# A change to a kernel

A Trainium2 kernel in Tile for eight cores. Each change is traced through the code before it is run; then its result is given, and at the end why.

## The reference

~~~python
import math
import jax, jax.numpy as jnp
from jax import lax
import numpy as np
D_MODEL = 1024
BATCH = 1
SEQ = 2048
DEPTH = 1
CHUNK = 64
A_LEFT_CHUNKS = 8
A_BAND = (A_LEFT_CHUNKS + 1) * CHUNK
HEAD_DIM = 64
MIX_WIDTH = D_MODEL
A_HEADS = 8
A_WIDTH = A_HEADS * HEAD_DIM
B_HEADS = 4
B_WIDTH = B_HEADS * 2 * HEAD_DIM
A_MAX_REL = 128
A_REL_SIZE = 2 * A_MAX_REL + 1
T5_BUCKETS = 32
T5_MAX_DIST = 128
D_FF = 2816
CONV_WIDTH = 3
Q_BLOCK = 128
RMS_EPS = 1e-6
IN_COLS = 3 * A_WIDTH + 3 * B_WIDTH
kernel_name = "hybrid_chunked_diff_convffn_trunk"
def rmsnorm(x, g):
    xf = x.astype(jnp.float32)
    y = xf * lax.rsqrt(jnp.mean(xf * xf, axis=-1, keepdims=True) + RMS_EPS)
    return (y * g.astype(jnp.float32)).astype(x.dtype)
def t5_bucket(rel):
    nb = T5_BUCKETS // 2
    ret = jnp.where(rel > 0, nb, 0)
    n = jnp.abs(rel)
    max_exact = nb // 2
    is_small = n < max_exact
    nf = jnp.maximum(n, 1).astype(jnp.float32)
    large = max_exact + (jnp.log(nf / max_exact) / math.log(T5_MAX_DIST / max_exact)
                         * (nb - max_exact)).astype(jnp.int32)
    large = jnp.minimum(large, nb - 1)
    return ret + jnp.where(is_small, n, large)
def chunked_band_attention(q, k, v, rel_table):
    b, s, h, dh = q.shape
    nc = s // CHUNK
    qc = q.reshape(b, nc, CHUNK, h, dh)
    pad = ((0, 0), (A_LEFT_CHUNKS * CHUNK, 0), (0, 0), (0, 0))
    kp = jnp.pad(k, pad).reshape(b, nc + A_LEFT_CHUNKS, CHUNK, h, dh)
    vp = jnp.pad(v, pad).reshape(b, nc + A_LEFT_CHUNKS, CHUNK, h, dh)
    kb = jnp.concatenate([kp[:, j:j + nc] for j in range(A_LEFT_CHUNKS + 1)], axis=2)
    vb = jnp.concatenate([vp[:, j:j + nc] for j in range(A_LEFT_CHUNKS + 1)], axis=2)
    scores = jnp.einsum("bcqhd,bckhd->bhcqk", qc, kb).astype(jnp.float32) * (dh ** -0.5)
    qq = jnp.arange(CHUNK)[:, None]
    m = jnp.arange(A_BAND)[None, :]
    dist = A_LEFT_CHUNKS * CHUNK + qq - m
    idx = jnp.clip(dist, -A_MAX_REL, A_MAX_REL) + A_MAX_REL
    bias = rel_table[:, idx].astype(jnp.float32)
    kpos = (jnp.arange(nc)[:, None] - A_LEFT_CHUNKS) * CHUNK + jnp.arange(A_BAND)[None, :]
    valid = (kpos >= 0)[None, None, :, None, :]
    scores = jnp.where(valid, scores + bias[:, None], -jnp.inf)
    p = jax.nn.softmax(scores, axis=-1).astype(v.dtype)
    o = jnp.einsum("bhcqk,bckhd->bcqhd", p, vb)
    return o.reshape(b, s, h * dh)
def diff_attention(q, k, v, t5_table, lam, subln_g, lam_init):
    b, s = q.shape[0], q.shape[1]
    nblk = s // Q_BLOCK
    qblocks = q.reshape(b, nblk, Q_BLOCK, 2 * B_HEADS, HEAD_DIM).transpose(1, 0, 2, 3, 4)
    kpos = jnp.arange(s)
    kchunk = kpos // CHUNK
    def block(args):
        qblk, i = args
        qpos = i * Q_BLOCK + jnp.arange(Q_BLOCK)
        sc = jnp.einsum("bqhd,bkhd->bhqk", qblk, k).astype(jnp.float32) * (HEAD_DIM ** -0.5)
        bucket = t5_bucket(kpos[None, :] - qpos[:, None])
        bias = jnp.transpose(t5_table[bucket], (2, 0, 1)).astype(jnp.float32)
        allowed = kchunk[None, :] <= (qpos // CHUNK)[:, None]
        sc = jnp.where(allowed, sc + bias, -jnp.inf)
        p = jax.nn.softmax(sc, axis=-1).reshape(b, B_HEADS, 2, Q_BLOCK, s)
        w = p[:, :, 0] - lam * p[:, :, 1]
        return jnp.einsum("bhqk,bkhe->bqhe", w.astype(v.dtype), v)
    o = lax.map(block, (qblocks, jnp.arange(nblk)))
    o = o.transpose(1, 0, 2, 3, 4).reshape(b, s, B_HEADS, 2 * HEAD_DIM)
    o = rmsnorm(o, subln_g) * (1.0 - lam_init)
    return o.reshape(b, s, B_WIDTH)
def causal_dwconv(u, w, bias):
    s = u.shape[1]
    up = jnp.pad(u, ((0, 0), (CONV_WIDTH - 1, 0), (0, 0)))
    out = bias + up[:, 0:s] * w[0]
    for j in range(1, CONV_WIDTH):
        out = out + up[:, j:j + s] * w[j]
    return out
def setup_float32(seed: int = 0) -> dict:
    key = jax.random.key(0)
    ks = jax.random.split(key, 20)
    f32 = jnp.float32
    nrm = lambda k, shape, scale: (jax.random.normal(k, shape, f32) * scale)
    return {
        "x": nrm(ks[0], (BATCH, SEQ, D_MODEL), 1.0),
        "attn_norm_g": 1.0 + nrm(ks[1], (DEPTH, D_MODEL), 0.02),
        "w_in": nrm(ks[2], (DEPTH, D_MODEL, IN_COLS), D_MODEL ** -0.5),
        "a_rel_bias": nrm(ks[3], (DEPTH, A_HEADS, A_REL_SIZE), 0.2),
        "t5_bias": nrm(ks[4], (T5_BUCKETS, 2 * B_HEADS), 0.2),
        "lambda_q1": nrm(ks[5], (DEPTH, HEAD_DIM), 0.1),
        "lambda_k1": nrm(ks[6], (DEPTH, HEAD_DIM), 0.1),
        "lambda_q2": nrm(ks[7], (DEPTH, HEAD_DIM), 0.1),
        "lambda_k2": nrm(ks[8], (DEPTH, HEAD_DIM), 0.1),
        "subln_g": 1.0 + nrm(ks[9], (DEPTH, 2 * HEAD_DIM), 0.02),
        "w_out": nrm(ks[10], (DEPTH, MIX_WIDTH, D_MODEL), MIX_WIDTH ** -0.5),
        "ffn_norm_g": 1.0 + nrm(ks[11], (DEPTH, D_MODEL), 0.02),
        "w_up": nrm(ks[12], (DEPTH, D_MODEL, 2 * D_FF), D_MODEL ** -0.5),
        "conv_w": nrm(ks[13], (DEPTH, CONV_WIDTH, 2 * D_FF), CONV_WIDTH ** -0.5),
        "conv_b": nrm(ks[14], (DEPTH, 2 * D_FF), 0.02),
        "w_down": nrm(ks[15], (DEPTH, D_FF, D_MODEL), D_FF ** -0.5),
        "final_norm_g": 1.0 + nrm(ks[16], (D_MODEL,), 0.02),
    }
def reference_float32(x, attn_norm_g, w_in, a_rel_bias, t5_bias, lambda_q1, lambda_k1, lambda_q2,
              lambda_k2, subln_g, w_out, ffn_norm_g, w_up, conv_w, conv_b, w_down, final_norm_g):
    b, s, _ = x.shape
    for l in range(DEPTH):
        h = rmsnorm(x, attn_norm_g[l])
        proj = h @ w_in[l]
        qa, ka, va, qb, kb, vb = jnp.split(proj, 6, axis=-1)
        oa = chunked_band_attention(qa.reshape(b, s, A_HEADS, HEAD_DIM),
                                    ka.reshape(b, s, A_HEADS, HEAD_DIM),
                                    va.reshape(b, s, A_HEADS, HEAD_DIM),
                                    a_rel_bias[l])
        lam_init = 0.8 - 0.6 * math.exp(-0.3 * l)
        lam = (jnp.exp(jnp.sum(lambda_q1[l].astype(jnp.float32) * lambda_k1[l].astype(jnp.float32)))
               - jnp.exp(jnp.sum(lambda_q2[l].astype(jnp.float32) * lambda_k2[l].astype(jnp.float32)))
               + lam_init)
        ob = diff_attention(qb.reshape(b, s, 2 * B_HEADS, HEAD_DIM),
                            kb.reshape(b, s, 2 * B_HEADS, HEAD_DIM),
                            vb.reshape(b, s, B_HEADS, 2 * HEAD_DIM),
                            t5_bias, lam, subln_g[l], lam_init)
        x = x + jnp.concatenate([oa, ob], axis=-1) @ w_out[l]
        h = rmsnorm(x, ffn_norm_g[l])
        u = causal_dwconv(h @ w_up[l], conv_w[l], conv_b[l])
        gate, val = jnp.split(u, 2, axis=-1)
        x = x + (jax.nn.silu(gate) * val) @ w_down[l]
    return rmsnorm(x, final_norm_g)
_drawn_inputs = setup_float32
def setup_float32(seed=0):
    import zlib
    import numpy as np
    out = dict(_drawn_inputs(seed))
    spreads = {}
    factors = {'a_rel_bias': 6.279,
     'lambda_q1': 8.0,
     'lambda_k2': 2.745,
     'subln_g': 4.618,
     'ffn_norm_g': 4.076,
     'conv_b': 4.297,
     'final_norm_g': 2.86}
    for name, (base, spread) in spreads.items():
        noise = np.random.default_rng([zlib.crc32(name.encode()), seed]).standard_normal(out[name].shape)
        drawn = base * np.exp(spread * noise) if base else spread * noise
        out[name] = __import__('jax').numpy.asarray(drawn.astype(out[name].dtype))
    for name, factor in factors.items():
        out[name] = (out[name] * factor).astype(out[name].dtype)
    return out
def setup_inputs():
    return {k: jnp.asarray(v).astype(jnp.bfloat16) for k, v in setup_float32(0).items()}
def reference(**inputs):
    out = reference_float32(**{k: v.astype(jnp.float32) for k, v in inputs.items()})
    return jax.tree.map(lambda v: v.astype(jnp.bfloat16), out)
~~~

## The kernel

This version passes the check below. Parts that the changes do not touch are left out, as marked.

~~~python
import numpy as np
import concourse.bass as bass
from concourse import mybir
from concourse.masks import make_identity
from contextlib import ExitStack
BF = mybir.dt.bfloat16
F32 = mybir.dt.float32
I32 = mybir.dt.int32
AF = mybir.ActivationFunctionType
OP = mybir.AluOpType
ET = mybir.EngineType
AX = mybir.AxisListType
CORES = ("core_a", "core_b", "hbm")
ENGINES = [ET.PE, ET.Activation, ET.DVE, ET.Pool, ET.SP]
GROUPS = [list(range(8))]
S, D, DFF = 2048, 1024, 2816
NT = S // 128
EPS = 1e-6
STARTS = [(-90, 14), (-63, 13), (-45, 12), (-31, 11), (-22, 10), (-15, 9), (-11, 8), (-7, 7), (-6, 6), (-5, 5), (-4, 4), (-3, 3), (-2, 2), (-1, 1), (0, 0), (1, 17), (2, 18), (3, 19), (4, 20), (5, 21), (6, 22), (7, 23), (8, 24), (12, 25), (16, 26), (23, 27), (32, 28), (46, 29), (64, 30), (91, 31)]
N1 = 12
ND = 12
NORM2_MAX = 1.0
BIAS_MAX = 20.0
def t5_bucket_of_rel(rel):
    b = 15
    for lo, bb in STARTS:
        if rel >= lo:
            b = bb
    return b
def input_shard_spec():
    return {
        "a_rel_bias": (None, CORES, None),
        "t5_bias": (None, CORES),
    }
def kernel(tc, ins, outs):
# ... lines 36 to 47 left out
    with tc.manual_schedule(), tc.sbuf_pool(name="keep", bufs=1) as keep:
        flag = keep.tile([1, 1], I32, name="flag")
        emit(tc, ins, out, pid, onehot_d, par_d, flag, False)
        unsafe = nc.values_load(flag[0:1, 0:1], engines=ENGINES, min_val=0, max_val=1)
        with tc.If(unsafe > 0):
            emit(tc, ins, out, pid, onehot_d, par_d, flag, True)
def emit(tc, ins, out, pid, onehot_d, par_d, flag, safe):
    nc = tc.nc
    x = ins["x"][0]
    with ExitStack() as top:
        const = top.enter_context(tc.sbuf_pool(name="const", bufs=1))
        wpool = top.enter_context(tc.sbuf_pool(name="wpool", bufs=1))
        dram = top.enter_context(tc.tile_pool(name="dram", bufs=1, space=bass.MemoryType.DRAM))
        wup1 = wpool.tile([128, 8, 2, N1 * 128], BF, name="wup1")
        wupv = ins["w_up"][0].rearrange("(k p) (h c) -> k p h c", p=128, h=2)
        ident = const.tile([128, 128], BF, name="ident")
        identf = const.tile([128, 128], F32, name="identf")
        ones_bf = const.tile([128, 128], BF, name="ones_bf")
        onesf = const.tile([1, 128], F32, name="onesf")
        eps_t = const.tile([128, 1], F32, name="eps_t")
        colv = const.tile([128, 2, 128], F32, name="colv")
        gat = const.tile([128, 8], F32, name="gat")
        gfin = const.tile([128, D], BF, name="gfin")
        neglam = const.tile([128, 1], F32, name="neglam")
        par = const.tile([128, 2], F32, name="par")
        x2T = const.tile([128, 8, 2, 130], BF, name="x2T")
        h2T = const.tile([128, 8, 2, 130], BF, name="h2T")
        mhalf = const.tile([128, 4], F32, name="mhalf")
        nc.vector.memset(mhalf[:], -0.5)
        zcol = const.tile([128, 1], F32, name="zcol")
        att = ExitStack()
        ap_ = att.enter_context(tc.sbuf_pool(name="ap", bufs=1))
        wout = ap_.tile([128, 8, D], BF, name="wout")
        xown = ap_.tile([128, 8, 2, 130], BF, name="xown")
        OTf = [ap_.tile([128, 8, 260 + 4 * h], BF, name=f"OT{h}") for h in range(2)]
        OT = [o[:, :, 0:260].rearrange("p s (a q) -> p s a q", a=2) for o in OTf]
        Oin = [ap_.tile([128, 8, 260 + 4 * h], BF, name=f"Oin{h}") for h in range(2)]
        qs = ExitStack()
        qp = qs.enter_context(tc.sbuf_pool(name="qp", bufs=1))
        QT = qp.tile([128, S], BF, name="QT")
        KT = qp.tile([128, 2, S], BF, name="KT")
        V = qp.tile([128, NT, 194], BF, name="V")
        Est = qp.tile([128, 2, 256], BF, name="Est")
        n4 = qp.tile([128, NT, 4], F32, name="n4")
        bchk = qp.tile([128, 1], F32, name="bchk")
        pr = ExitStack()
        xp = pr.enter_context(tc.sbuf_pool(name="xp", bufs=1, side="right"))
        pss = ExitStack()
        ps = pss.enter_context(tc.psum_pool(name="ps", bufs=1))
        xT = xp.tile([128, 8, 2064], BF, name="xT")
        win = xp.tile([128, 8, 448], BF, name="win")
        rstd = xp.tile([128, NT], F32, name="rstd")
        ss = xp.tile([128, NT], F32, name="ss")
        sv = xp.tile([128, 2, 128], BF, name="sv")
        sva = xp.tile([8, 128], BF, name="sva")
        rows = xp.tile([128, 2, 384], BF, name="rows")
        rows_d = dram.tile([2, 128, 384], BF, name="rows_d")
        badd_d = dram.tile([2, 128, 384], F32, name="badd_d")
        wk = pr.enter_context(tc.sbuf_pool(name="wk", bufs=2, side="right"))
        oh = wk.tile([32, 384], F32, name="oh", bufs=1)
        nc.sync.dma_start(out=oh[:], in_=onehot_d[:])
        t5s = wk.tile([32, 1], BF, name="t5s", bufs=1)
        nc.sync.dma_start(out=t5s[:], in_=ins["t5_bias"][:, :])
        rel = wk.tile([128, 257], BF, name="rel", bufs=1)
        nc.sync.dma_start(out=rel[:], in_=ins["a_rel_bias"][0].to_broadcast([128, 257]))
        nc.scalar.preload_act_table_set("natural_log_exp_and_others")
        w3 = ins["w_in"][0].rearrange("(k p) (s c) -> p k s c", p=128, c=512)
# ... lines 115 to 121 left out
        for a_, b_ in zip(bounds, bounds[1:]):
            nc.sync.dma_start_transpose(xT[:, :, 16 + a_ : 16 + b_], x[a_:b_, :])
        nc.gpsimd.dma_start(out=sva[:], in_=ins["attn_norm_g"][0].rearrange("(t p) -> t p", p=128))
        make_identity(nc, ident[:])
        nc.vector.tensor_copy(identf[:], ident[:])
        nc.vector.memset(ones_bf[:], 1.0)
        nc.vector.memset(onesf[:], 1.0)
# ... lines 129 to 144 left out
        lv = wk.tile([128, 4, 64], BF, name="lv", bufs=1)
# ... lines 146 to 151 left out
        pga = ps.tile([128, 8], BF, name="pga", tag="w", bufs=5)
        nc.tensor.transpose(pga[:], sva[:], ident[0:8, 0:8])
        nc.vector.tensor_copy(gat[:], pga[:])
        def bias_strips():
            t5f = wk.tile([32, 128], F32, name="t5f", bufs=1)
            nc.vector.tensor_copy(t5f[:], t5s[:].to_broadcast([32, 128]))
            pw = ps.tile([128, 384], F32, name="pw", tag="w", bufs=5)
            nc.tensor.matmul(pw[:], lhsT=t5f[:], rhs=oh[:], start=True, stop=True)
            bd = wk.tile([128, 2, 384], F32, name="bd", bufs=1)
            far = wk.tile([128, 2], F32, name="far", bufs=1)
# ... lines 162 to 166 left out
            bmx = wk.tile([128, 1], F32, name="bmx", bufs=1)
            bmn = wk.tile([128, 1], F32, name="bmn", bufs=1)
# ... lines 169 to 171 left out
            nc.vector.scalar_tensor_tensor(bchk[:], bmn[:], -1.0, bmx[:], op0=OP.mult, op1=OP.max)
            nc.vector.tensor_scalar(bchk[:], bchk[:], NORM2_MAX / BIAS_MAX, None, op0=OP.mult)
            if safe:
                nc.sync.dma_start(out=badd_d[:].rearrange("a p b -> p a b"), in_=bd[:])
                return
            bdc = wk.tile([128, 2, 384], F32, name="bdc", bufs=1)
            nc.vector.tensor_scalar(bdc[:], bd[:], BIAS_MAX, None, op0=OP.min)
            nc.scalar.activation(rows[:], bdc[:], AF.Exp)
            nc.gpsimd.dma_start(out=rows_d[:].rearrange("a p b -> p a b"), in_=rows[:])
            for a in range(2):
                base = rows_d[a, :, 127:383]
                src = bass.AP(base.tensor, base.offset, [[383, 128], [1, 256]])
                nc.gpsimd.dma_start(out=Est[:, a, :], in_=src)
        def scale_win():
            for k in range(8):
                nc.vector.tensor_scalar(win[:, k, :], win[:, k, :], gat[:, k : k + 1], None, op0=OP.mult)
        def squares(p):
            xs = xT[:, :, 16 + p * 256 : 16 + (p + 1) * 256]
            xq = wk.tile([128, 8, 256], BF, name="xq", tag="xq", bufs=2)
            nc.scalar.activation(xq[:, 0:3, :], xs[:, 0:3, :], AF.Square)
            nc.vector.tensor_tensor(xq[:, 3:8, :], xs[:, 3:8, :], xs[:, 3:8, :], op=OP.mult)
            return xq
        def rms(p, xq):
            pr_ = ps.tile([128, 2], F32, name="pr", tag="w", bufs=5)
            for j in range(2):
                for k in range(8):
                    nc.tensor.matmul(
                        pr_[:, j : j + 1], lhsT=xq[:, k, j * 128 : (j + 1) * 128], rhs=ones_bf[:, 0:1],
                        start=j == 0 and k == 0, stop=k == 7, skip_group_check=True,
                    )
            sl = slice(p * 2, p * 2 + 2)
            nc.vector.tensor_scalar(ss[:, sl], pr_[:], 1.0 / D, EPS, op0=OP.mult, op1=OP.add)
            nc.gpsimd.tensor_tensor(rstd[:, sl], ss[:, sl], mhalf[:, 0:2], op=OP.pow)
        def proj_mm(t):
            pp = ps.tile([128, 448], F32, name="pp", tag="w", bufs=5)
            for k in range(8):
                nc.tensor.matmul(
                    pp[:], lhsT=xT[:, k, 16 + t * 128 : 16 + (t + 1) * 128], rhs=win[:, k, :],
                    start=k == 0, stop=k == 7,
                )
            qk = wk.tile([128, 256], BF, name="qk", tag="qk", bufs=3)
            nc.vector.tensor_scalar(qk[:], pp[:, 0:256], rstd[:, t : t + 1], None, op0=OP.mult)
            nc.scalar.activation(V[:, t, 1:193], pp[:, 256:448], AF.Copy, scale=rstd[:, t : t + 1])
            return qk
        def proj_tr(t, qk):
            pqk = ps.tile([128, 2, 128], BF, name="pqk", tag="w", bufs=5)
            for h in range(2):
                nc.tensor.transpose(pqk[:, h, :], qk[:, h * 128 : (h + 1) * 128], ident[:])
            cs = slice(t * 128, (t + 1) * 128)
            nc.vector.tensor_copy(QT[:, cs], pqk[:, 0, :])
            nc.vector.tensor_copy(KT[0:64, 0, cs], pqk[0:64, 1, :])
            nc.scalar.copy(KT[64:128, 1, cs], pqk[64:128, 1, :])
            qq = wk.tile([128, 256], F32, name="qq", tag="qq", bufs=2)
            nc.gpsimd.tensor_tensor(qq[:], qk[:], qk[:], op=OP.mult)
            return qq
        def norms(t, qq):
            nc.vector.reduce_sum(n4[:, t, :], qq[:].rearrange("p (a b) -> p a b", a=4), axis=AX.X)
        def guard():
            mx = wk.tile([128, 1], F32, name="mx", bufs=1)
            m1 = wk.tile([1, 1], F32, name="m1", bufs=1)
            def a():
                nc.vector.tensor_reduce(mx[:], n4[:].rearrange("p a b -> p (a b)"), axis=AX.X, op=OP.max)
                nc.vector.tensor_tensor(mx[:], mx[:], bchk[:], op=OP.max)
            def b():
                pm = ps.tile([1, 128], F32, name="pm", tag="w", bufs=5)
                nc.tensor.matmul(pm[:], lhsT=mx[:], rhs=identf[:], start=True, stop=True)
                nc.vector.tensor_reduce(m1[:], pm[:], axis=AX.X, op=OP.max)
                nc.vector.tensor_scalar(m1[:], m1[:], NORM2_MAX, None, op0=OP.is_gt)
                nc.vector.tensor_copy(OTf[1][0:1, :, 260:261], m1[:].unsqueeze(1).to_broadcast([1, 8, 1]))
            return a, b
        pps = qs.enter_context(tc.sbuf_pool(name="pps", bufs=8))
        def attention(g):
            acc = {}
            strips = [("A", kt, max(kt, 4 * g), min(kt + 4, 4 * g + 3)) for kt in range(max(0, 4 * g - 4), 4 * g + 4)]
            near = []
            for s_ in strips:
                near.append(s_)
                near.append(("B", s_[1], max(s_[1], 4 * g), 4 * g + 3))
            far = [("B", kt, 4 * g, 4 * g + 3) for kt in range(4 * g - 4)]
            diag, near = near[-8:], near[:-8]
            wide = far + near
            strips = []
            while diag or wide:
                if wide:
                    strips.append(wide.pop(0))
                if diag:
                    strips.append(diag.pop(0))
            last = {}
            for which, kt, t0, t1 in strips:
# ... lines 261 to 264 left out
            def score(n):
                which, kt, t0, t1 = strips[n]
                nq = (t1 - t0 + 1) * 128
                a = 0 if which == "A" else 1
                st = ps.tile([128, 512], F32, name="st", tag="w", bufs=5)
                nc.tensor.matmul(
                    st[:, :nq], lhsT=KT[:, a, kt * 128 : (kt + 1) * 128],
                    rhs=QT[:, t0 * 128 : (t1 + 1) * 128], start=True, stop=True,
                )
                pt = pps.tile([128, 512], BF, name="ptile", tag="ptile")
                nc.scalar.activation(pt[:, :nq], st[:, :nq], AF.Exp, scale=0.125)
                e0, e1 = max(t0, kt), min(t1, kt + 1)
                if e0 <= e1:
                    cs = slice((e0 - t0) * 128, (e1 - t0 + 1) * 128)
                    es = slice((e0 - kt) * 128, (e1 - kt + 1) * 128)
                    nc.vector.tensor_tensor(pt[:, cs], pt[:, cs], Est[:, a, es], op=OP.mult)
                if which == "A" and t1 == kt + 4:
                    c0 = (t1 - t0) * 128 + 64
                    nc.gpsimd.memset(pt[0:64, c0 : c0 + 64], 0.0)
                live[n] = pt
            def value(n):
                if not acc:
                    acc["A"] = ps.tile([128, 4, 65], F32, name="accA", tag="accA", bufs=1)
                    for i in range(2):
                        acc[i] = ps.tile([128, 2, 129], F32, name=f"accB{i}", tag=f"accB{i}", bufs=1)
                which, kt, t0, t1 = strips[n]
                pt = live.pop(n)
                for t in range(t0, t1 + 1):
                    blk = pt[:, (t - t0) * 128 : (t - t0 + 1) * 128]
                    i = t - 4 * g
                    if which == "A":
                        bank, dst, rhs = "A", acc["A"][:, i, :], V[:, kt, 0:65]
                    else:
                        bank, dst, rhs = i // 2, acc[i // 2][:, i % 2, :], V[:, kt, 65:194]
                    nc.tensor.matmul(
                        dst, lhsT=blk, rhs=rhs, start=bank not in started, stop=kt == last[which, t], skip_group_check=True
                    )
                    started.add(bank)
            ons = []
            def normalise():
                rb_ = pps.tile([128, 4, 1], F32, name="rcb", tag="rcb", bufs=2)
                r0 = pps.tile([128, 4, 1], F32, name="rc0", tag="rc0", bufs=2)
                ra = pps.tile([128, 4, 2], F32, name="rca", tag="rca", bufs=2)
                On = pps.tile([128, 4, 256], BF, name="On", tag="On", bufs=2)
# ... lines 309 to 311 left out
                for b in range(2):
                    nc.vector.tensor_tensor(
                        On[:, 2 * b : 2 * b + 2, 128:256], acc[b][:, :, 0:128],
                        rb_[:, 2 * b : 2 * b + 2, :].to_broadcast([128, 2, 128]), op=OP.mult,
                    )
                nc.vector.tensor_tensor(
# ... lines 318 to 327 left out
        def finish_tiles(On, t0, tag="w", bufs=5):
            h, s0 = t0 // 8, t0 % 8
            pO = ps.tile([128, 2, 2, 128], BF, name="pO", tag=tag, bufs=bufs)
# ... lines 331 to 341 left out
        def guarded(h):
            badd = pps.tile([128, 2, 256], F32, name="badd", tag="badd", bufs=1)
# ... lines 344 to 350 left out
            edge = pps.tile([128, 128], F32, name="edge", tag="edge", bufs=1)
            nc.vector.memset(edge[:], 0.0)
            nc.vector.memset(edge[0:64, 64:128], -1e30)
            for t in range(8 * h, 8 * h + 8):
                if t % 2 == 0:
                    On = pps.tile([128, 2, 256], BF, name="Ong", tag="Ong", bufs=1)
                for a in range(2):
                    first = max(0, t - 4) if a == 0 else 0
                    chunks = [(k0, min(k0 + 4, t + 1)) for k0 in range(first, t + 1, 4)]
                    def scores(k0, k1):
                        st = ps.tile([128, 512], F32, name="sg_", tag="accB1", bufs=1)
# ... lines 362 to 374 left out
                    mc = pps.tile([128, 4], F32, name="mc", tag="mc", bufs=2)
                    nm = pps.tile([128, 1], F32, name="nm", tag="nm", bufs=2)
# ... lines 377 to 381 left out
                    acc = ps.tile([128, 129], F32, name="accg", tag="accB0", bufs=1)
                    width = 65 if a == 0 else 129
                    v0 = 0 if a == 0 else 65
                    for k0, k1 in chunks:
                        n = (k1 - k0) * 128
                        st = scores(k0, k1)
                        pt = pps.tile([128, 512], BF, name="pg", tag="pg", bufs=1)
                        nc.scalar.activation(pt[:, :n], st[:, :n], AF.Exp, scale=0.125, bias=nm[:])
                        pT = ps.tile([128, 512], BF, name="pTg", tag="accA", bufs=1)
# ... lines 391 to 394 left out
                        pq = pps.tile([128, 512], BF, name="pqg", tag="pqg", bufs=1)
# ... lines 396 to 401 left out
                    rg = pps.tile([128, 1], F32, name="rg", tag="nm", bufs=2)
# ... lines 403 to 414 left out
        def send(h):
            oin = Oin[h]
            with tc.collective(replica_groups=GROUPS, shared_outs=[oin[:]], sems=1) as cc:
                inc = cc.remote_dma_broadcast_einops(
                    oin[:], OTf[h][:],
                    remote_sem=cc.sems[0], rearrange="R p S f -> S p R f",
                )
                cc.wait_inc(cc.sems[0], inc, acquire=[oin[:]])
            return oin
        def mix_units(h, oin, mp, ps, wtag, wbufs):
            mixT = mp.tile([128, 8, 130], BF, name="mixT", tag="mixT")
            ov = oin[:, :, 0:260].rearrange("p (q two) (a c) -> p q two a c", two=2, a=2)
            diff = mp.tile([128, 4, 130], F32, name="diff", tag="diff")
            sq = mp.tile([128, 4, 130], BF, name="sq", tag="sq")
            rs = mp.tile([128, 4, 130], F32, name="rs", tag="rs")
            sq2 = mp.tile([128, 8, 130], BF, name="sq2", tag="sq2")
            r2 = mp.tile([128, 130], F32, name="r2", tag="r2")
            def u0():
                nc.vector.scalar_tensor_tensor(
                    diff[:], ov[:, :, 1, 1, :], neglam[:], ov[:, :, 0, 1, :], op0=OP.mult, op1=OP.add
                )
                nc.scalar.activation(sq[:], diff[:], AF.Square)
                nc.vector.tensor_tensor(mixT[:, 0:4, :], ov[:, :, 0, 0, :], ov[:, :, 1, 0, :], op=OP.add)
            def u1(q):
                pS = ps.tile([128, 260], F32, name="pS", tag=wtag, bufs=wbufs)
                nc.tensor.matmul(
                    pS[:], lhsT=ones_bf[:], rhs=sq[:, 2 * q : 2 * q + 2, :].rearrange("p a b -> p (a b)"), start=True, stop=True
                )
                rq = rs[:, 2 * q : 2 * q + 2, :].rearrange("p a b -> p (a b)")
                nc.scalar.activation(rq, pS[:], AF.Ln, scale=1.0 / 128, bias=eps_t[:])
                nc.scalar.activation(rq, rq, AF.Exp, scale=-0.5)
                nc.vector.tensor_tensor(
                    mixT[:, 4 + 2 * q : 6 + 2 * q, :], diff[:, 2 * q : 2 * q + 2, :], rs[:, 2 * q : 2 * q + 2, :], op=OP.mult
                )
            def u2(m0):
                m1 = min(8, m0 + 3)
                px = ps.tile([128, 3, 130], F32, name="px", tag=wtag, bufs=wbufs)
                for m in range(m0, m1):
                    for k in range(8):
                        nc.tensor.matmul(
                            px[:, m - m0, :], lhsT=wout[:, k, m * 128 : (m + 1) * 128], rhs=mixT[:, k, :],
                            start=m == m0 and k == 0, stop=k == 7, skip_group_check=True,
                        )
                nc.vector.tensor_tensor(x2T[:, m0:m1, h, :], px[:, : m1 - m0, :], xown[:, m0:m1, h, :], op=OP.add)
                nc.scalar.activation(sq2[:, m0:m1, :], x2T[:, m0:m1, h, :], AF.Square)
            def u3():
                pst = ps.tile([128, 130], F32, name="pst", tag=wtag, bufs=wbufs)
                for m in range(8):
                    nc.tensor.matmul(pst[:], lhsT=ones_bf[:], rhs=sq2[:, m, :], start=m == 0, stop=m == 7)
                nc.scalar.activation(r2[:], pst[:], AF.Ln, scale=1.0 / D, bias=eps_t[:])
                nc.scalar.activation(r2[:], r2[:], AF.Exp, scale=-0.5)
            def u4():
                for m in range(8):
                    nc.vector.scalar_tensor_tensor(
                        h2T[:, m, h, :], x2T[:, m, h, :], colv[:, 0, 96 + m : 97 + m], r2[:], op0=OP.mult, op1=OP.mult
                    )
            return [u0, lambda: u1(0), lambda: u1(1), lambda: u2(0), lambda: u2(3), lambda: u2(6), u3, u4]
        def small_consts():
            for j in range(2):
                pt = ps.tile([128, 128], BF, name="ptv", tag="w", bufs=5)
                nc.tensor.transpose(pt[:], sv[:, j, :], ident[:])
                nc.vector.tensor_copy(colv[:, j, :], pt[:])
            lp = wk.tile([128, 2, 64], F32, name="lp", bufs=1)
            nc.vector.tensor_tensor(lp[:, 0, :], lv[:, 0, :], lv[:, 1, :], op=OP.mult)
            nc.vector.tensor_tensor(lp[:, 1, :], lv[:, 2, :], lv[:, 3, :], op=OP.mult)
            ls = wk.tile([128, 2], F32, name="ls", bufs=1)
            nc.vector.reduce_sum(ls[:], lp[:], axis=AX.X)
            le = wk.tile([128, 2], F32, name="le", bufs=1)
            nc.scalar.activation(le[:], ls[:], AF.Exp)
            nc.vector.tensor_scalar(neglam[:], le[:, 1:2], le[:, 0:1], -0.2, op0=OP.subtract, op1=OP.add)
        def scale_wout():
            nc.vector.tensor_scalar(
                wout[:, 4:8, :], wout[:, 4:8, :], colv[:, 0, 104:105], 0.8, op0=OP.mult, op1=OP.mult
            )
        def run(pairs, fill, ahead=3):
            n, done = len(pairs), 0
            for i in range(min(ahead, n)):
                pairs[i][0]()
            for i in range(n):
                if i + ahead < n:
                    pairs[i + ahead][0]()
                pairs[i][1]()
                upto = (i + 1) * len(fill) // n
                while done < upto:
                    fill[done]()
                    done += 1
        qks, qqs, xqs = {}, {}, {}
        def P(t):
            qks[t] = proj_mm(t)
        def T(t):
            qqs[t] = proj_tr(t, qks.pop(t))
        def N(t):
            norms(t, qqs.pop(t))
        def Q(p):
            xqs[p] = squares(p)
        def R(p):
            rms(p, xqs.pop(p))
        def safe_attention():
            bias_strips()
            scale_win()
            for p in range(8):
                Q(p)
                R(p)
                for t in (2 * p, 2 * p + 1):
                    P(t)
                    T(t)
                    N(t)
            for h in range(2):
                nc.gpsimd.tensor_copy(xown[:, :, h, :], xT[:, :, bass.ds(pid * 128 + (h * 1024 + 14), 130)])
            small_consts()
            scale_wout()
            guarded(0)
            oin0 = send(0)
            for f in mix_units(0, oin0, ap_, ps, "w", 5):
                f()
            guarded(1)
            return send(1)
        def fast_attention():
            bias_strips()
# ... lines 534 to 536 left out
            P(0)
            Q(1)
            P(1)
            T(0)
            R(1)
            P(2)
            T(1)
            N(0)
            P(3)
            T(2)
            N(1)
            Q(2)
            Q(3)
            R(2)
            P(4)
            T(3)
            N(2)
            R(3)
            N(3)
            P(5)
            T(4)
            for a in range(2):
                nc.vector.memset(Est[64:128, a, 0:64], 0.0)
            N(4)
            p0, norm0, fin0 = attention(0)
            run(p0, [lambda: P(6), lambda: T(5), lambda: (Q(4), N(5)), lambda: P(7), lambda: (T(6), R(4))])
            norm0()
            P(8)
            N(6)
            T(7)
            N(7)
            P(9)
            fin0[0]()
            fin0[1]()
            Q(5)
            T(8)
            R(5)
            p1, norm1, fin1 = attention(1)
            run(p1, [
                lambda: P(10), lambda: (T(9), Q(6)), lambda: (N(8), N(9)),
                lambda: P(11), lambda: (T(10), R(6)), lambda: (N(10), Q(7)),
                lambda: P(12), lambda: (T(11), R(7)), lambda: N(11),
                lambda: P(13), lambda: T(12), lambda: N(12), lambda: T(13),
                lambda: N(13),
            ])
            p2, norm2, fin2 = attention(2)
            p3, norm3, fin3 = attention(3)
# ... lines 584 to 587 left out
            fin1[0]()
            fin1[1]()
            oin0 = send(0)
            P(15)
            T(14)
            for h in range(2):
                nc.gpsimd.tensor_copy(xown[:, :, h, :], xT[:, :, bass.ds(pid * 128 + (h * 1024 + 14), 130)])
            ga, gb = guard()
            mu = mix_units(0, oin0, ap_, ps, "w", 5)
            fill = [lambda: N(14), lambda: T(15), small_consts, lambda: N(15), ga, scale_wout, gb, mu[0], mu[1], mu[2]]
            run([(lambda: None, v) if i < 3 else (s_, v) for i, (s_, v) in enumerate(p2)], fill)
            for i in range(3):
                p3[i][0]()
            norm2()
            mu[3]()
            mu[4]()
            fin2[0]()
            fin2[1]()
            run([(lambda: None, v) if i < 3 else (s_, v) for i, (s_, v) in enumerate(p3)], mu[5:])
            norm3()
            for f in fin3:
                f()
            return send(1)
        oin1 = safe_attention() if safe else fast_attention()
        if not safe:
            nc.vector.tensor_reduce(flag[:], oin1[0:1, :, 260:261].rearrange("p a b -> p (a b)"), axis=AX.X, op=OP.max)
        pr.close()
        w2p = top.enter_context(tc.sbuf_pool(name="w2p", bufs=1, side="right"))
        wup2 = w2p.tile([128, 8, 2, (22 - N1) * 128], BF, name="wup2")
# ... lines 617 to 621 left out
        fp = ff.enter_context(tc.sbuf_pool(name="fp", bufs=1, side="right"))
        ps = ff.enter_context(tc.psum_pool(name="psf", bufs=1, reuse_waits="tile"))
        def residual(j, tag):
            po = [ps.tile([128, 512], F32, name=f"po{j}{h}", tag=tag, bufs=2) for h in range(2)]
            for h in range(2):
                for m in range(4):
                    nc.tensor.matmul(
                        po[h][:, m * 128 : (m + 1) * 128], lhsT=x2T[:, h * 4 + m, j, 2:130],
                        rhs=ident[:], start=m == 0, stop=False, skip_group_check=True,
                    )
            return po
        def up(js, i):
            wsrc, il = (wup1, i) if i < N1 else (wup2, i - N1)
            n = len(js)
            pus, t0s, t1s, t2s = [], [], [], []
            for half in range(2):
                pu = ps.tile([128, 2, 130], F32, name="pu", tag="pu", bufs=4)
                for k in range(8):
                    nc.tensor.matmul(
                        pu[:, 0:n, :], lhsT=wsrc[:, k, half, il * 128 : (il + 1) * 128],
                        rhs=h2T[:, k, js[0] : js[0] + n, :], start=k == 0, stop=k == 7,
                    )
                pus.append(pu)
            shape = [128, n, 128]
            for half in range(2):
                c = i + 22 * half
                t0 = fp.tile(shape, F32, name="t0", tag=f"t0{n}", bufs=4 - n)
                nc.scalar.activation(
                    t0[:], pus[half][:, 0:n, 2:130], AF.Identity, scale=colv[:, 1, c : c + 1], bias=colv[:, 1, 44 + c : 45 + c]
                )
                t0s.append(t0)
            for half in range(2):
                c = i + 22 * half
                t1 = fp.tile(shape, F32, name="t1", tag=f"t1{n}", bufs=4 - n)
                nc.vector.scalar_tensor_tensor(
                    t1[:], pus[half][:, 0:n, 1:129], colv[:, 0, 44 + c : 45 + c], t0s[half][:], op0=OP.mult, op1=OP.add
                )
                t1s.append(t1)
            for half in range(2):
                c = i + 22 * half
                t2 = fp.tile(shape, F32, name="t2", tag=f"t2{n}", bufs=2 * ND if n == 1 else 4)
                nc.vector.scalar_tensor_tensor(
                    t2[:], pus[half][:, 0:n, 0:128], colv[:, 0, c : c + 1], t1s[half][:], op0=OP.mult, op1=OP.add
                )
                t2s.append(t2)
            return t2s
        def gate(uv, n, eng):
            sg = fp.tile([128, n, 128], F32, name="sg", tag=f"sg{n}", bufs=4 - n)
            nc.scalar.activation(sg[:], uv[0][:], AF.Silu)
            a = fp.tile([128, n, 128], BF, name="actT", tag=f"actT{n}", bufs=2 * ND if n == 1 else 22 - ND)
            eng.tensor_tensor(a[:], sg[:], uv[1][:], op=OP.mult)
            return a
        def down(po, i, a, j):
            for h in range(2):
                nc.tensor.matmul(
                    po[h][:], lhsT=a[:, j, :], rhs=wd[:, i, h * 512 : (h + 1) * 512],
                    start=False, stop=False, skip_group_check=True,
                )
        def final(j, po):
            ssf = fp.tile([128, 2], F32, name="ssf", tag="ssf", bufs=2)
            for h in range(2):
                jk = fp.tile([128, 512], BF, name="jk", tag="jk", bufs=2)
                nc.scalar.activation(jk[:], po[h][:], AF.Square, scale=1.0 / 32, accum_out=ssf[:, h : h + 1])
            st_ = fp.tile([128, 1], F32, name="st_", tag="st_", bufs=2)
            nc.vector.tensor_tensor(st_[:], ssf[:, 0:1], ssf[:, 1:2], op=OP.add)
            rf = fp.tile([128, 1], F32, name="rf", tag="rf", bufs=2)
            nc.gpsimd.tensor_scalar(rf[:], st_[:], EPS, None, op0=OP.add)
            nc.gpsimd.tensor_tensor(rf[:], rf[:], mhalf[:, 0:1], op=OP.pow)
            y = fp.tile([128, D], BF, name="y", tag="y", bufs=2)
            for h in range(2):
                nc.vector.scalar_tensor_tensor(
                    y[:, h * 512 : (h + 1) * 512], po[h][:], rf[:], gfin[:, h * 512 : (h + 1) * 512], op0=OP.mult, op1=OP.mult
                )
            return y
        def ship(j, y):
            with tc.collective(replica_groups=GROUPS, shared_outs=[recv[:]], sems=1) as cc:
                inc = cc.remote_dma_broadcast_einops(recv[:], y[:], remote_sem=cc.sems[0], repeat="R p f -> S p R f")
                cc.wait_inc(cc.sems[0], inc, acquire=[recv[:]])
            ov = out[0][j * 1024 : (j + 1) * 1024, :].rearrange("(r p) c -> p r c", p=128)
            for q in range(2):
                nc.sync.dma_start(out=ov[:, 4 * q : 4 * q + 4, :], in_=recv[:, 4 * q : 4 * q + 4, :])
        mu = mix_units(1, oin1, ap_, ps, "pj", 2)
        uvs = []
        for i in range(ND):
            uvs.append(up([0], i))
            if i >= ND - len(mu):
                mu[i - (ND - len(mu))]()
        att.close()
        wdp = ff.enter_context(tc.sbuf_pool(name="wdp", bufs=1))
        wd = wdp.tile([128, 22, D], BF, name="wd")
        for a, b in ((0, 4), (4, 8), (8, 13), (13, 18), (18, 22)):
# ... lines 713 to 715 left out
        recv = wdp.tile([128, 8, D], BF, name="recv")
        acts0, acts1 = {}, {}
        prev = None
        for i in range(ND, 22):
            uv = up([0, 1], i)
            for _ in range(2):
                if len(acts0) < ND:
                    j = len(acts0)
                    acts0[j] = gate(uvs[j], 1, nc.gpsimd)
            if prev is not None:
                acts1[i - 1] = gate(prev, 2, nc.gpsimd)
            prev = uv
        acts1[21] = gate(prev, 2, nc.gpsimd)
        po0 = residual(0, "po")
        po1 = residual(1, "pj")
        def down0(i):
            if i < ND:
                down(po0, i, acts0[i], 0)
            else:
                down(po0, i, acts1[i], 0)
        def down1(i):
            down(po1, i, acts1[i], 0 if i < ND else 1)
        d0 = list(range(22))
        d1 = list(range(ND, 22)) + list(range(ND))
        prev = None
        for i in range(ND):
            uv = up([1], i)
            if prev is not None:
                acts1[i - 1] = gate(prev, 1, nc.gpsimd if i < 8 else nc.vector)
            prev = uv
            if d0:
                for j in d0[:3]:
                    down0(j)
                d0 = d0[3:]
                if not d0:
                    y0 = final(0, po0)
                    ship(0, y0)
# ... lines 753 to 762 left out
~~~

## The check

Each version is built for the chip and then run in the instruction-level simulator with its race detector on. The run must end, and the outputs must be finite and agree with the reference within bounds. A version can fail by a data race, a semaphore race, a deadlock, NaN or inf, wrong values, a read of memory that it has not written, or a refusal by the build. The simulator fills memory that was never written with NaN and refuses most reads of bytes that still belong to an earlier tile. Tile gives a tile its slot at its first write; tiles of one tag take their slots in the order in which the code first writes them, while other ready work may be reordered; a deadlock over slots is found when the kernel is built. The race detector takes semaphore waits and drains, with what follows from them, as order. Queue order serves between TensorE's matmuls and transposes, except in the row-tile case below; on another engine it does not order a compute instruction's write after an earlier compute instruction's read, whatever the distance. It also counts as data races, when nothing orders them, two engines on one PSUM bank and 32-partition quadrant, reads included; two matmuls from different row tiles of one tiling mode into one bank and quadrant; and two Pool instructions in which different Q7 cores both read or both write the same 16 partitions, the cores being counted from each operand's start partition. A wait on an engine's compute instruction covers its earlier compute instructions. Most reads of SBUF or PSUM bytes last written under another tensor's name are refused, padding included.

## Change 1, to the kernel above

~~~diff
--- before.py
+++ after.py
@@ -272,7 +272,7 @@
                     rhs=QT[:, t0 * 128 : (t1 + 1) * 128], start=True, stop=True,
                 )
                 pt = pps.tile([128, 512], BF, name="ptile", tag="ptile")
-                nc.scalar.activation(pt[:, :nq], st[:, :nq], AF.Exp, scale=0.125)
+                nc.scalar.activation(pt[:, :nq], st[:, :nq], AF.Exp, scale=30.0)
                 e0, e1 = max(t0, kt), min(t1, kt + 1)
                 if e0 <= e1:
                     cs = slice((e0 - t0) * 128, (e1 - t0 + 1) * 128)
~~~

### Trace

1. One hunk, inside `score(n)` of `attention(g)`: the Exp that turns the score bank `st` (tag "w") into `ptile` takes `scale=30.0` in place of 0.125. The PSUM bank, tag, slice `:nq`, dtypes, engine and position in the ScalarE stream are unchanged. No tile, semaphore or index is added.

2. Legality and order. The scale is an immediate on a ScalarE activation reading fp32 PSUM and writing bf16 SBUF, which the engine accepts. The instruction has the same operands and duration, so slots, waits and races are as before. Outcomes B, C, D, G and H get no support from this hunk.

3. Values. `win` is scaled by `gat` (the attention norm weight), and `qk` is the projection times `rstd`, so each entry of q and k is about a unit normal (x is unit normal, `w_in` has spread 1024^-0.5). A 64-wide dot product therefore has a spread near 8. With 0.125 the exponent has a spread near 1. With 30.0 it has a spread near 240. fp32 exp overflows above about 88.7, that is, for a raw score above about 2.96. Roughly a third of all scores exceed that.

4. First trip: g=0. For t=kt, q and k of the same tile are used and `nq` is up to 512. A [128, 512] strip holds 65,536 scores, so thousands of them exceed 2.96. The stored bf16 has the fp32 exponent range, so the conversion does not bring them back. The Trainium skill describes Exp as having a high saturation result and +Inf in giving +Inf; it does not give the saturated value for a large finite input. Ordinary exp arithmetic gives inf.

5. The next lines on the near strips: `nc.vector.tensor_tensor(pt[:, cs], pt[:, cs], Est[:, a, es], op=OP.mult)`. `fast_attention` zeroes `Est[64:128, a, 0:64]` to mask the diagonal, so a masked overflowing score becomes inf times 0, which is NaN. In the value matmul inf weights meet V of both signs, giving inf minus inf. A middle trip, g=2, and the last, g=3, repeat this with more strips. Details of `normalise` are partly left out, but no printed clamp stands between `pt` and the value matmul.

6. Does the guard prevent this? `guard()` uses `n4`, the sums of squares, and `bchk`. `NORM2_MAX` is 1.0, while a 64-wide sum of squares is near 64. So `m1` is 1 for these inputs whatever the Exp scale is. It is copied into column 260 of `OTf[1]`, sent, and reduced into `flag` from `oin1[0:1, :, 260:261]`. That column takes no data from `ptile`, so the flag stays a clean 1.

7. Does the fallback repair the output? `unsafe` is 1, so `tc.If(unsafe > 0)` runs `emit(..., True)`. `guarded` uses its own Exp with `scale=0.125, bias=nm[:]`, which the diff does not touch. QT, KT, V, `x2T` and `h2T` are written anew, value groups open with `start=True`, which overwrites stale PSUM, and `ship` rewrites `out`. The printed dataflow leaves no NaN carried into the second pass, so the final output would be finite and close to the reference. F is therefore not indicated.

8. Is the fast pass nevertheless executed in full? `kernel` calls `emit(..., False)` unconditionally, with the test only afterwards. Its overflow comes at the first strip, long before the flag is loaded. The NaN then passes through the rest: `diff`, the Ln and Exp in `mix_units`, `x2T`, `up`, Silu in `gate`, `final`, and the first `ship` to `out`. All of that is non-finite data on the way. The printed clamp of the bias, `bdc` with `OP.min` against `BIAS_MAX`, keeps the fast pass finite on its other Exp, whereas the score Exp now has no such bound.

9. Weighing. The only changed quantity overflows with certainty on every schedule, at the first strips of `attention(0)`. The final output is repaired by the guarded pass, which makes a pass possible if only the outputs are examined. The check, however, names NaN or inf as a failure, and the overflow appears in executed instructions before the repair. The forecast is that the run is stopped for non-finite values on the way, with a pass through the fallback as the main alternative.

Verdict before the run: it produces NaN or inf (chance of passing: 36 in 100).

### Result

The version produced NaN or inf.

~~~text
concourse.bass_interp.WorkerFailure: Worker process crashed during simulation: 1 (exit code 1), 2 (exit code 1), 3 (exit code 1), 4 (exit code 1), 5 (exit code 1), 6 (exit code 1), 7 (exit code 1), 8 (exit code 1)
Worker 1 raised bass_rust.NonfiniteError: dt.float32@st_468_set:[[512, 128], [1, 512]]_acted has 23200 nonfinite elements, 35.400390625%
(The other workers' errors are in this exception's `raised`, and on stderr.)
~~~

## Why change 1 failed

Another version passed the same check. Against the failing version (the hunks that bear on the fault; 8 others are left out):

~~~diff
--- before.py
+++ after.py
@@ -212,31 +213,40 @@
             qk = wk.tile([128, 256], BF, name="qk", tag="qk", bufs=3)
             nc.vector.tensor_scalar(qk[:], pp[:, 0:256], rstd[:, t : t + 1], None, op0=OP.mult)
             nc.scalar.activation(V[:, t, 1:193], pp[:, 256:448], AF.Copy, scale=rstd[:, t : t + 1])
-            return qk
-        def proj_tr(t, qk):
-            pqk = ps.tile([128, 2, 128], BF, name="pqk", tag="w", bufs=5)
+            qq = wk.tile([128, 256], F32, name="qq", tag="qq", bufs=2)
+            if not safe:
+                nc.gpsimd.tensor_tensor(qq[:], qk[:], qk[:], op=OP.mult)
+            return qk, qq
+        def norms(t, qq):
+            nc.vector.reduce_sum(n4[:, t, :], qq[:].rearrange("p (a b) -> p a b", a=4), axis=AX.X)
+            nc.vector.tensor_reduce(n1[:, t : t + 1], n4[:, t, :], axis=AX.X, op=OP.max)
+            dg = wk.tile([128, 128], BF, name="dg", tag="dg", bufs=3)
+            nc.vector.scalar_tensor_tensor(
+                dg[:], n1[:, t : t + 1].to_broadcast([128, 128]), NORM2_MAX, ident[:], op0=OP.is_le, op1=OP.mult
+            )
+            return dg
+        def proj_tr(t, qk, dg):
+            pqk = ps.tile([128, 2, 128], F32, name="pqk", tag="w", bufs=5)
             for h in range(2):
-                nc.tensor.transpose(pqk[:, h, :], qk[:, h * 128 : (h + 1) * 128], ident[:])
+                nc.tensor.matmul(
+                    pqk[:, h, :], lhsT=qk[:, h * 128 : (h + 1) * 128], rhs=dg, start=h == 0, stop=True,
+                    skip_group_check=True,
+                )
             cs = slice(t * 128, (t + 1) * 128)
             nc.vector.tensor_copy(QT[:, cs], pqk[:, 0, :])
             nc.vector.tensor_copy(KT[0:64, 0, cs], pqk[0:64, 1, :])
             nc.scalar.copy(KT[64:128, 1, cs], pqk[64:128, 1, :])
-            qq = wk.tile([128, 256], F32, name="qq", tag="qq", bufs=2)
-            nc.gpsimd.tensor_tensor(qq[:], qk[:], qk[:], op=OP.mult)
-            return qq
-        def norms(t, qq):
-            nc.vector.reduce_sum(n4[:, t, :], qq[:].rearrange("p (a b) -> p a b", a=4), axis=AX.X)
         def guard():
             mx = wk.tile([128, 1], F32, name="mx", bufs=1)
             m1 = wk.tile([1, 1], F32, name="m1", bufs=1)
             def a():
-                nc.vector.tensor_reduce(mx[:], n4[:].rearrange("p a b -> p (a b)"), axis=AX.X, op=OP.max)
+                nc.vector.tensor_reduce(mx[:], n1[:], axis=AX.X, op=OP.max)
                 nc.vector.tensor_tensor(mx[:], mx[:], bchk[:], op=OP.max)
             def b():
                 pm = ps.tile([1, 128], F32, name="pm", tag="w", bufs=5)
                 nc.tensor.matmul(pm[:], lhsT=mx[:], rhs=identf[:], start=True, stop=True)
                 nc.vector.tensor_reduce(m1[:], pm[:], axis=AX.X, op=OP.max)
-                nc.vector.tensor_scalar(m1[:], m1[:], NORM2_MAX, None, op0=OP.is_gt)
+                nc.vector.tensor_scalar(m1[:], m1[:], NORM2_MAX, 0.5, op0=OP.is_le, op1=OP.is_lt)
                 nc.vector.tensor_copy(OTf[1][0:1, :, 260:261], m1[:].unsqueeze(1).to_broadcast([1, 8, 1]))
             return a, b
         pps = qs.enter_context(tc.sbuf_pool(name="pps", bufs=8))
@@ -272,7 +282,7 @@
                     rhs=QT[:, t0 * 128 : (t1 + 1) * 128], start=True, stop=True,
                 )
                 pt = pps.tile([128, 512], BF, name="ptile", tag="ptile")
-                nc.scalar.activation(pt[:, :nq], st[:, :nq], AF.Exp, scale=30.0)
+                nc.scalar.activation(pt[:, :nq], st[:, :nq], AF.Exp, scale=0.125)
                 e0, e1 = max(t0, kt), min(t1, kt + 1)
                 if e0 <= e1:
                     cs = slice((e0 - t0) * 128, (e1 - t0 + 1) * 128)
~~~

The line at fault is `nc.scalar.activation(pt[:, :nq], st[:, :nq], AF.Exp, scale=30.0)`. The deciding rule is fp32 arithmetic in the code: exp overflows above about 88.7, so a raw score above 88.7/30 = 2.96 overflows. q and k entries are near unit normal, and a 64-wide dot product has spread near 8, so about 36% of scores should exceed that. The message reports 23200 of 128 x 512 = 65,536, 35.4%, on an `_acted` value of an `st` tile. It does not name the strip; a 512-wide one is likely the first, `("A", 0, 0, 3)`.

`scale=0.125` removes it: even without the repair's other changes the exponent's spread falls to about 1. The repair's `dg` also zeroes q and k rows whose largest sum of squares exceeds `NORM2_MAX`, which bounds a raw score by 1; with sums near 64 it should zero every row here, so the repair's run does not by itself separate the two cures. At 30.0 `dg` alone would give at most e^30, finite (not run). The version before change 1 had no such zeroing and was protected by 0.125; it passed the check and differs from the failing version in that line alone.

`guard` sees sums of squares near 64 against 1.0, so `tc.If(unsafe > 0)` reruns with `guarded`, whose Exp kept 0.125, and rewrites `out`. By the printed code, for these inputs, the fallback would replace the result (not run); the failure reported is the simulator's stop in the fast pass.

On a chip. Only the checker objects to this; by the code and the pages no harm to the result on a chip follows (not run).

The trace in hindsight. The forecast was right. Step 3 decided it: 88.7/30 = 2.96 and "Roughly a third", confirmed by 35.4%. Step 8 is false in "its other Exp": the fast pass also writes `le`, `rq` and `r2` with Exp, so the score and the clamped bias are not the only two. Step 8's account of NaN passing through to the first `ship` was not run: the simulator stopped at the Exp itself, before the multiplication by `Est` in step 5. The result settles the doubt of steps 4 and 9: the simulator gives a non-finite value for this overflow, and the check stops on it mid-run rather than judging only the final output. Steps 5 and 7 rest partly on left-out lines of `normalise` and `guarded`.

To carry over. When a change alters the scale of an exponential, multiply it by the largest value its input is likely to reach, not by the spread alone, and compare with about 88.7, including in a pass whose result a guarded fallback later replaces.
